# A change to a kernel

A Trainium2 kernel in Tile. Each change is traced through the code before it is run; then its result is given, and at the end why.

## The inputs

From the reference program:

~~~python
D_MODEL = 1024
BATCH = 1
SEQ = 256
DEPTH = 2
GRID_W = 64
CTX_LEN = 256
N_HEADS = 8
N_KV_HEADS = 2
HEAD_DIM = 128
Q_PER_KV = N_HEADS // N_KV_HEADS
ROPE_THETA = 10000.0
Q_BLOCK = 128
GLA_HEADS = 4
GLA_DK = D_MODEL // 2 // GLA_HEADS
GLA_DV = D_MODEL // GLA_HEADS
GLA_RANK = 16
GLA_TAU = 16.0
GLA_CHUNK = 64
CONV_CH = D_MODEL
CONV_WIDTH = 31
D_FF = -(-8 * D_MODEL // (3 * 256)) * 256
ALPHA = (2.0 * DEPTH) ** 0.25
BETA = (8.0 * DEPTH) ** -0.25
NORM_EPS = 1e-6
ATT_Q = N_HEADS * HEAD_DIM
ATT_KV = N_KV_HEADS * HEAD_DIM
GLA_K = GLA_HEADS * GLA_DK
GLA_V = GLA_HEADS * GLA_DV
N_BRANCH = 3
MEM_SPLITS = (ATT_KV, ATT_KV, GLA_K, GLA_V, 2 * GLA_RANK)
REST_SPLITS = (ATT_Q, GLA_K, GLA_V, 2 * CONV_CH, N_BRANCH * D_MODEL)
MEM_COLS = sum(MEM_SPLITS)
IN_COLS = MEM_COLS + sum(REST_SPLITS)
kernel_name = 'hybrid_gla_conformer_gqa_diffusion_trunk'
_drawn_inputs = setup_inputs
def setup_inputs(seed: int = 0) -> dict:
    key = jax.random.key(seed)
    ks = jax.random.split(key, 27)
    def nrm(i, shape, scale):
        return jax.random.normal(ks[i], shape, jnp.float32) * scale
    D = D_MODEL
    L = DEPTH
    return {
        'x': nrm(0, (BATCH, SEQ, D), 1.0),
        'c': nrm(1, (BATCH, D), 1.0),
        'ctx': nrm(2, (BATCH, CTX_LEN, D), 1.0),
        'c_ctx': nrm(3, (D,), 1.0),
        'w_ada': nrm(4, (L, D, 6 * D), 0.3 * D ** -0.5),
        'b_ada': nrm(5, (L, 6 * D), 0.02),
        'w_in': nrm(6, (L, D, IN_COLS), D ** -0.5),
        'q_norm': 1.0 + nrm(7, (L, HEAD_DIM), 0.02),
        'k_norm': 1.0 + nrm(8, (L, HEAD_DIM), 0.02),
        'w_att_o': nrm(9, (L, ATT_Q, D), ATT_Q ** -0.5),
        'gla_w_a2': nrm(10, (L, 2, GLA_RANK, GLA_K), GLA_RANK ** -0.5),
        'gla_b_a': nrm(11, (L, 2, GLA_K), 0.5),
        'gla_norm': 1.0 + nrm(12, (L, GLA_DV), 0.02),
        'w_gla_o': nrm(13, (L, GLA_V, D), GLA_V ** -0.5),
        'conv_w_dw': nrm(14, (L, CONV_WIDTH, 1, CONV_CH), CONV_WIDTH ** -0.5),
        'conv_b_dw': nrm(15, (L, CONV_CH), 0.02),
        'conv_ln_g': 1.0 + nrm(16, (L, CONV_CH), 0.02),
        'conv_ln_b': nrm(17, (L, CONV_CH), 0.02),
        'w_conv_o': nrm(18, (L, CONV_CH, D), CONV_CH ** -0.5),
        'w_out': nrm(19, (L, D, D), BETA * D ** -0.5),
        'ln1_g': 1.0 + nrm(20, (L, D), 0.02),
        'ln1_b': nrm(21, (L, D), 0.02),
        'w_ff_gate': nrm(22, (L, D, D_FF), D ** -0.5),
        'w_ff_up': nrm(23, (L, D, D_FF), D ** -0.5),
        'w_ff_down': nrm(24, (L, D_FF, D), BETA * D_FF ** -0.5),
        'ln2_g': 1.0 + nrm(25, (L, D), 0.02),
        'ln2_b': nrm(26, (L, D), 0.02),
    }
def setup_inputs(seed=0):
    import zlib
    import numpy as np
    out = dict(_drawn_inputs(seed))
    spreads = {}
    factors = {'ctx': 8.0,
     'c_ctx': 8.0,
     'b_ada': 6.691,
     'q_norm': 8.0,
     'k_norm': 8.0,
     'w_att_o': 7.242,
     'gla_w_a2': 8.0,
     'gla_b_a': 8.0,
     'gla_norm': 28.108,
     'conv_b_dw': 8.0,
     'conv_ln_g': 29.324,
     'conv_ln_b': 28.357}
    for name, (base, spread) in spreads.items():
        noise = np.random.default_rng([zlib.crc32(name.encode()), seed]).standard_normal(out[name].shape)
        drawn = base * np.exp(spread * noise) if base else spread * noise
        out[name] = jnp.asarray(drawn.astype(out[name].dtype))
    for name, factor in factors.items():
        out[name] = (out[name] * factor).astype(out[name].dtype)
    return out
~~~

## The kernel

This version passes the check below. Parts that the changes do not touch are left out, as marked.

~~~python
import math
import numpy as np
import concourse.bacc as bacc
import concourse.bass as bass
import concourse.tile as tile
from concourse import mybir
from concourse.bass_utils import run_bass_kernel_spmd
from concourse.masks import make_identity
F32 = mybir.dt.float32
F32R = mybir.dt.float32r
U8 = mybir.dt.uint8
BF16 = mybir.dt.bfloat16
AF = mybir.ActivationFunctionType
ALU = mybir.AluOpType
AX = mybir.AxisListType
DEPTH = 2
D = 1024
KC = 8
NH = 8
HD = 128
GH = 4
CW = 31
DFF = 2816
FC = DFF // 128
ALPHA = (2.0 * DEPTH) ** 0.25
EPS = 1e-6
QSCALE = 128 ** -0.5
CONV_LAG = (2500, 2500)
EVAC = 400
LATE = 80
NX_GLU, NX_FF = 2, 3
LEVELS = (1, 2, 4, 8, 16, 32, 64)
OFF = {1: 0, 2: 256, 4: 384, 8: 448, 16: 480, 32: 496, 64: 504, 128: 508}
NSUM = 510
FM_KG, FM_QG, FM_R, FM_GA, FM_GG, FM_GATE = 0, 4, 8, 16, 24, 32
C_TAP, C_CB, C_CG, C_CBETA, C_BA, C_GN, C_QN, C_KN, NCOL = 0, 248, 256, 264, 272, 280, 282, 283, 284
def cap(t, off, dims):
    a = t[:]
    return bass.AP(tensor=a.tensor, offset=a.offset + off, ap=[list(a.ap[0])] + [list(d) for d in dims])
def win(y, sel, off):
    return cap(y, sel.start * 271 + off, [[271, sel.stop - sel.start], [1, 256]])
class Trunk:
    BUFS = dict(hl=32, y=8, qt=8, kv=2, g=6, raw=5, whi=3, wlo=2, t4=4, tA=2, tB=4, pt=2, S=3, h1=3, sm=10, sa=8, sg=6, st=4,
                mc=4, cacc=1, jk=1)
    def __init__(self, nc, tc, I, O, pool, psum, cpool):
        self.nc, self.tc, self.I, self.O = nc, tc, I, O
        self.pool, self.psum, self.cpool = pool, psum, cpool
        self.n = 0
        self.fenced = self.lastmm = None
        self.bg = []
        self.ahead = 30
    def nm(self, s):
        self.n += 1
        return f"{s}_{self.n}"
    def T(self, tag, shape, dt=F32, name=None):
        return self.pool.tile(shape, dt, tag=tag, bufs=self.BUFS[tag], name=self.nm(name or tag))
    def pair(self, tag="hl"):
        return self.T(tag, [128, 512], F32R, name="hi"), self.T(tag, [128, 512], F32R, name="lo")
    def PS(self, tag, shape=(128, 512)):
        return self.psum.tile(list(shape), F32, tag=tag, bufs=dict(mm=4, tr=2, sd=2)[tag], name=self.nm(tag))
    def step(self, n=1):
        for _ in range(n):
            for g in self.bg[:2]:
                try:
                    next(g)
                except StopIteration:
                    self.bg.remove(g)
    def rstd(self, out, in_, mul, add, n, tag="sm"):
        nc = self.nc
        t = self.T(tag, [128, 4])
        if mul is None:
            nc.gpsimd.tensor_scalar(out=t[:, :n], in0=in_, scalar1=add, scalar2=None, op0=ALU.add)
        else:
            nc.gpsimd.tensor_scalar(out=t[:, :n], in0=in_, scalar1=mul, scalar2=add, op0=ALU.mult, op1=ALU.add)
        nc.gpsimd.tensor_tensor(out=out, in0=t[:, :n], in1=self.mhalf.to_broadcast([128, n]), op=ALU.pow)
    def split(self, hi, lo, src, eng=None):
        nc = self.nc
        nc.scalar.activation(out=hi, in_=src, func=AF.Copy)
        (eng or nc.vector).tensor_tensor(out=lo, in0=src, in1=hi.bitcast(F32), op=ALU.subtract)
    def wload(self, src, n=1024):
        nc, tc = self.nc, self.tc
        with tc.high_priority(offset=self.ahead):
            raw = self.T("raw", [128, 1024])
            nc.sync.dma_start(out=raw[:, :n], in_=src)
            hi = self.T("whi", [128, 1024], F32R)
            lo = self.T("wlo", [128, 1024], F32R)
            self.split(hi[:, :n], lo[:, :n], raw[:, :n])
        return hi, lo
    def wload_hl(self, src):
        nc = self.nc
        with self.tc.high_priority(offset=self.ahead):
            raw = self.T("raw", [128, 1024])
            nc.sync.dma_start(out=raw, in_=src)
            his, los = [], []
            for kk in range(2):
                hi, lo = self.pair()
                self.split(hi, lo, raw[:, kk * 512:(kk + 1) * 512])
                his.append(hi)
                los.append(lo)
        return his, los
    def evac(self):
        return self.tc.high_priority(offset=EVAC)
    def after(self, i, name):
        self.tc.add_manual_dep(i.ins, name, mybir.DependencyInfo(
            mybir.DependencyClass.NoSync, mybir.DependencyReason.DATA), reason="order")
    def mm(self, *a, **k):
        i = self.nc.tensor.matmul(*a, **k)
        if self.fenced is not None:
            self.after(i, self.fenced)
            self.fenced = None
        self.lastmm = i.ins.name
    def fence(self):
        self.fenced = self.lastmm
    def mm3(self, ps, w, xs, first, last):
        (wh, wl), (xh, xl) = w, xs
        mm = self.mm
        mm(ps, wh, xh, start=first, stop=False)
        mm(ps, wh, xl, start=False, stop=False)
        mm(ps, wl, xh, start=False, stop=last)
    def fm(self, src, ps, mov, m=128):
        hi, lo = self.wload(src, KC * m)
        for k in range(KC):
            s = slice(k * m, (k + 1) * m)
            self.mm3(ps, (hi[:, s], lo[:, s]), mov[k], k == 0, k == KC - 1)
    def tm(self, srcs, stat, tiles, tail, done, pre=None, ncol=512, deep=False):
        pss = [self.PS("mm") for _ in tiles]
        nk = 2 * len(srcs)
        mm = self.mm
        def part(i, t, j, hi, lo):
            o = pss[i][:, :ncol]
            for kk in range(2):
                k = 2 * j + kk
                s = slice(kk * ncol, (kk + 1) * ncol)
                wh, wl = (hi[kk], lo[kk]) if deep and j >= len(srcs) - tail else (hi[:, s], lo[:, s])
                xh, xl = stat(t, k)
                mm(o, xh, wh, start=(k == 0), stop=False)
                mm(o, xh, wl, start=False, stop=False)
                mm(o, xl, wh, start=False, stop=(k == nk - 1))
# ... lines 139 to 156 left out
    def consts(self):
        nc, I, cp = self.nc, self.I, self.cpool
        def C(name, shape, dt=F32):
            return cp.tile(shape, dt, name=name)
# ... lines 161 to 170 left out
        for g in range(2):
            nc.vector.tensor_reduce(out=self.sel[:, g:g + 1], in_=self.ident[:, 16 * g:128:32], op=ALU.add, axis=AX.X)
        self.sc = C("sc", [128, KC, 32])
        self.masks = C("masks", [128, len(LEVELS), 128], U8)
    def load_consts(self):
        nc, I = self.nc, self.I
        mf = self.T("t4", [128, len(LEVELS), 128], name="mf")
        nc.sync.dma_start(out=mf, in_=I["masks"])
        nc.vector.tensor_copy(self.masks, mf)
    def layer_consts(self, l):
        nc, I = self.nc, self.I
        cols = self.cpool.tile([128, NCOL], F32, tag="cols", bufs=1, name=self.nm("cols"))
        nc.sync.dma_start(out=cols, in_=I["cols"][l])
        for a, n in ((C_TAP, 8 * CW), (C_CG, 16), (C_GN, 2)):
            nc.vector.tensor_scalar(out=cols[:, a:a + n], in0=cols[:, a:a + n], scalar1=0.5, scalar2=None,
                                    op0=ALU.mult)
        self.col = cols
        qk = self.T("h1", [128, 2, 128], name="qk")
        nc.sync.dma_start(out=qk, in_=I["qknorm"][l].unsqueeze(0).to_broadcast([128, 2, 128]))
        cs = self.T("t4", [128, 2, 2, 128], name="cs")
# ... lines 191 to 197 left out
    def silu_c(self):
        nc = self.nc
        c = self.T("tB", [128, KC, 32])
        nc.sync.dma_start(out=c, in_=self.I["cc"])
        t = self.T("tB", [128, KC, 32])
        nc.scalar.activation(out=t, in_=c, func=AF.Tanh, scale=0.5)
        nc.vector.tensor_scalar(out=t, in0=t, scalar1=0.5, scalar2=0.5, op0=ALU.mult, op1=ALU.add)
        nc.vector.tensor_tensor(out=self.sc, in0=t, in1=c, op=ALU.mult)
    def ada_head(self, l, res):
        nc, I = self.nc, self.I
# ... lines 208 to 238 left out
    def ada_gen(self, l, r, res):
        nc, I = self.nc, self.I
        ps = self.PS("mm")
        for k in range(KC):
            for hf in range(2):
# ... lines 244 to 246 left out
                for g in range(2):
                    gg = 2 * hf + g
                    nc.tensor.matmul(ps[32 * gg:32 * gg + 32, :], self.sc[:, k, :], raw[:, g * 512:(g + 1) * 512],
                                     start=(k == 0), stop=(k == KC - 1))
            yield
        b = self.T("tB", [128, 512])
        nc.sync.dma_start(out=b, in_=I["b_ada"][l, r - 1])
        m = self.T("tB", [128, 512])
        nc.vector.tensor_tensor(out=m, in0=ps, in1=b, op=ALU.add)
        tr = self.PS("tr", (128, 4, 128))
        for t in range(4):
            nc.tensor.transpose(tr[:, t, :], m[:, t * 128:(t + 1) * 128], self.ident)
        mc = self.T("mc", [128, 32], name="modcol")
        for s in range(2):
# ... lines 261 to 263 left out
        if r == 2:
            for s in range(2):
                nc.vector.tensor_scalar(out=mc[:, s * 16:s * 16 + 8], in0=mc[:, s * 16:s * 16 + 8],
                                        scalar1=1.0, scalar2=None, op0=ALU.add)
        for s in range(2):
            for n in range(2):
                row = 32 * (n + 2 * (r - 1)) + 16 * s
                nc.sync.dma_start(out=self.grow[2 * l + r - 1][s:s + 1, n * 512:(n + 1) * 512], in_=m[row:row + 1, :])
        res[(l, r)] = mc
        yield
    def stats(self, st):
        nc = self.nc
        mv = self.T("sm", [128, 2])
        nc.vector.bn_aggr(out=mv, in_=st)
        rs = self.T("sm", [128, 1])
        self.rstd(rs, mv[:, 1:2], None, EPS, 1)
        return mv, rs
    def modulate(self, xn, s, shc, scc, h, col, ks=range(0, KC, 2)):
        nc = self.nc
        for k2 in ks:
            tr = self.PS("tr", (128, 2, 256))
            for kk in range(2):
                for t in range(2):
                    nc.tensor.transpose(tr[:, kk, t * 128:(t + 1) * 128],
                                        xn[t][(k2 + kk) // 4][:, (k2 + kk) % 4 * 128:((k2 + kk) % 4 + 1) * 128], self.ident)
            for kk in range(2):
                k = k2 + kk
                hi, lo = h(k)
                a = slice(col(k), col(k) + 256)
                t = self.T("h1", [128, 256], name="mt")
                for out in (hi[:, a], t):
                    nc.scalar.activation(out=out, in_=tr[:, kk, :], func=AF.Identity,
                                         scale=scc[:, k:k + 1], bias=shc[:, k:k + 1])
                nc.vector.tensor_tensor(out=lo[:, a], in0=t, in1=hi[:, a].bitcast(F32), op=ALU.subtract)
    def k_proc(self, t, ps, rope):
        nc = self.nc
        kn = self.T("h1", [128, 2, 128], name="kn")
        with self.evac():
            nc.scalar.activation(out=kn, in_=ps[:, :256].rearrange("p (v d) -> p v d", v=2), func=AF.Copy)
            nc.scalar.activation(out=self.v[:, t, :], in_=ps[:, 256:512], func=AF.Copy)
        ss = self.T("sm", [128, 2])
        for v in range(2):
# ... lines 306 to 309 left out
        if rope:
            kr = self.T("h1", [128, 2, 128], name="kr")
            self.roped(kn, kr, self.rope[1][:, t], 2, nc.gpsimd)
            kn = kr
        nc.vector.tensor_tensor(out=kn, in0=kn, in1=rk.unsqueeze(2).to_broadcast([128, 2, 128]), op=ALU.mult)
        with self.tc.high_priority(offset=-LATE):
            tr = self.PS("tr", (128, 2, 128))
            for v in range(2):
                nc.tensor.transpose(tr[:, v, :], kn[:, v, :], self.ident)
            nc.scalar.activation(out=self.kT[:, :, t * 128:(t + 1) * 128], in_=tr, func=AF.Copy,
                                 scale=1.0 if rope else self.col[:, C_KN:C_KN + 1])
    def roped(self, x, c, tab, n, eng):
        eng.tensor_tensor(out=c, in0=x, in1=tab[:, 0:1, :].to_broadcast([128, n, 128]), op=ALU.mult)
        eng.tensor_tensor(out=x, in0=x, in1=tab[:, 1:2, :].to_broadcast([128, n, 128]), op=ALU.mult)
        sw = x.rearrange("p n (i two) -> p n i two", two=2)
        cw = c.rearrange("p n (i two) -> p n i two", two=2)
        eng.tensor_tensor(out=cw, in0=cw, in1=sw[:, :, :, ::-1], op=ALU.add)
    def q_proc(self, t, n, ps, rope):
        nc = self.nc
        ss = self.T("sm", [128, 4])
        sc = self.cpool.tile([128, 4], F32, tag="qsc", bufs=16, name=self.nm("qsc"))
        pv = ps.rearrange("p (h d) -> p h d", h=4)
        qr = self.T("tB", [128, 4, 128], name="qr")
        with self.evac():
            for h in range(4):
# ... lines 335 to 338 left out
            else:
                nc.scalar.activation(out=qr, in_=pv, func=AF.Copy)
        self.rstd(sc, ss, None, HD * EPS, 4)
        qT = self.T("qt", [128, 4, 128], name="qT")
        with self.tc.high_priority(offset=-LATE):
            tr = self.PS("mm" if n else "tr", (128, 4, 128))
            for h in range(4):
                nc.tensor.transpose(tr[:, h, :], qr[:, h, :], self.ident)
            nc.scalar.activation(out=qT, in_=tr, func=AF.Copy, scale=1.0 if rope else self.col[:, C_QN:C_QN + 1])
        self.qT[(t, n)] = (qT, sc)
    def attend(self, st, n, oa, ntok):
# ... lines 350 to 353 left out
        P = {}
        def scores(hh, tt):
            qT, sc = self.qT[(2 * st + tt, n)]
            ps = self.PS("sd")
            nc.tensor.matmul(ps[:, :nk], qT[:, hh, :], self.kT[:, n, ko:512], start=True, stop=True)
            mx = self.T("sa", [128, 1])
            nc.vector.tensor_reduce(out=mx, in_=ps[:, :nk], op=ALU.max, axis=AX.X)
            nb = self.T("sa", [128, 1])
            nc.vector.scalar_tensor_tensor(out=nb, in0=mx, scalar=-1.0, in1=sc[:, hh:hh + 1],
                                           op0=ALU.mult, op1=ALU.mult)
            p = self.T("tA", [128, 512], name="P")
            sm = self.T("sa", [128, 1])
            nc.scalar.activation(out=p[:, :nk], in_=ps[:, :nk], func=AF.Exp, scale=sc[:, hh:hh + 1], bias=nb,
                                 accum_out=sm)
            ri = self.T("sa", [128, 1])
            nc.vector.reciprocal(out=ri, in_=sm)
            nc.vector.tensor_scalar(out=p[:, :nk], in0=p[:, :nk], scalar1=ri, scalar2=None, op0=ALU.mult)
            P[(hh, tt)] = p
        def values(hh, tt):
            h = 4 * n + hh
            t = 2 * st + tt
            p = P.pop((hh, tt))
            tr = self.PS("tr", (128, 4, 128))
            for c in range(nkc):
                nc.tensor.transpose(tr[:, c, :], p[:, c * 128:(c + 1) * 128], self.ident)
            pt = self.T("pt", [128, 4, 128], name="pt")
            nc.scalar.activation(out=pt[:, :nkc], in_=tr[:, :nkc, :], func=AF.Copy)
            po = self.PS("sd", (128, 128))
            for c in range(nkc):
                nc.tensor.matmul(po, self.v[:, ko // 128 + c, n * 128:(n + 1) * 128],
                                 pt[:, c, :], start=(c == 0), stop=(c == nkc - 1))
            cpg = 512 // ntok
            hi, lo = oa[h // cpg]
            a = (h % cpg) * 256 + t * 128
            self.split(hi[:, a:a + 128], lo[:, a:a + 128], po)
        units = [(hh, tt) for hh in range(4) for tt in range(2)]
        for i, u in enumerate(units + [None]):
            if u:
                scores(*u)
            if i:
                values(*units[i - 1])
            if i % 2 == 0 and i:
                yield
    def gla_prep(self, h):
        nc = self.nc
        ea = [self.T("tB", [128, 512], name="ea") for _ in range(2)]
        sums = [self.T("t4", [128, 2, NSUM], name="sums") for _ in range(2)]
        w2 = self.T("h1", [128, 2, 128], name="w2")
        nc.sync.dma_start(out=w2[:32], in_=self.I["w2"][self.l, h])
        for d in range(2):
            ps = self.PS("sd")
            nc.tensor.matmul(ps, w2[:32, d, :], self.glrT, start=True, stop=True)
            b = self.col[:, C_BA + d * 4 + h:C_BA + d * 4 + h + 1]
            nc.scalar.activation(out=ea[d], in_=ps, func=AF.Abs, bias=b)
            for s in range(2):
                nc.vector.tensor_scalar(out=sums[s][:, d, 0:256], in0=ps[:, s * 256:(s + 1) * 256], scalar1=b,
                                        scalar2=0.0, op0=ALU.add, op1=ALU.min)
        for d in range(2):
            nc.scalar.activation(out=ea[d], in_=ea[d], func=AF.Exp, scale=-1.0)
        for d in range(2):
            nc.scalar.activation(out=ea[d], in_=ea[d], func=AF.Ln, bias=1.0)
        for s in (1, 0):
            for d in range(2):
                g = sums[s][:, d, 0:256]
                nc.vector.tensor_tensor(out=g, in0=g, in1=ea[d][:, s * 256:(s + 1) * 256], op=ALU.subtract)
            for lev in LEVELS:
                a, n = OFF[lev], 256 // lev
                nc.vector.tensor_tensor(out=sums[s][:, :, a + n:a + n + n // 2], in0=sums[s][:, :, a:a + n:2],
                                        in1=sums[s][:, :, a + 1:a + n:2], op=ALU.add)
            nc.scalar.activation(out=sums[s], in_=sums[s], func=AF.Exp, scale=1.0 / 16)
        return sums
    def gla_head(self, h, kq, vg, og, last, me):
        nc = self.nc
        W = 256
        E = self.gla_prep(h)
        yield
        while self.bg[0] is not me[0]:
            yield
        X, at = {}, {}
        order = (1, 0)
        for s in order:
            X[s] = self.T("kv", [128, 4, W], name="X")
            nc.scalar.activation(out=cap(X[s], W, [[2 * W, 2], [1, W]]),
                                 in_=kq[s][:, 0:1, :].to_broadcast([128, 2, W]), func=AF.Copy)
            if last and s == 1:
                continue
            nc.vector.tensor_tensor(out=cap(X[s], 2 * W, [[-2 * W, 2], [1, W]]), in0=E[s][:, :, 0:W],
                                    in1=kq[s][:, 1:2, :].to_broadcast([128, 2, W]), op=ALU.mult)
            at[s] = self.T("h1", [128, 2, 128], name="at")
            ps = self.PS("sd", (128, 2, 128))
            for c in range(2):
                a = slice(c * 128, (c + 1) * 128)
                nc.tensor.matmul(ps[:, c, :], kq[s][:, 0, a], kq[s][:, 1, a], start=True, stop=True)
            nc.vector.scalar_tensor_tensor(out=at[s], in0=ps, scalar=2.0,
                                           in1=self.ident.unsqueeze(1).to_broadcast([128, 2, 128]),
                                           op0=ALU.mult, op1=ALU.mult)
        yield
        for i, lev in enumerate(LEVELS):
            nb = W // (2 * lev)
            for s in order:
                full = not (last and s == 1)
                if full:
# ... lines 456 to 461 left out
                    else:
                        kk = self.T("h1", [128, W], name="kk")
                        dk = [[2 * lev, nb], [2 * W + lev, 2], [1, lev]]
                        nc.scalar.activation(out=cap(kk, 0, [[2 * lev, nb], [lev, 2], [1, lev]]), in_=cap(X[s], W, dk),
                                             func=AF.Copy)
                    for c in range(2):
                        nc.tensor.matmul(ps[:, c, :], kk[:, c * 128:(c + 1) * 128], cap(X[s], c * 128, dims),
                                         start=True, stop=True)
                    nc.vector.copy_predicated(at[s], self.masks[:, i:i + 1, :].to_broadcast([128, 2, 128]), ps)
                o = OFF[lev]
# ... lines 472 to 487 left out
        S = {}
        for s in order:
            need = [(0, 0), (1, 1)] if s == 0 else [(0, 0), (0, 1), (1, 1), (1, 0)]
            tr = self.PS("tr", (128, 4, 128))
            for i, (d, c) in enumerate(need):
                nc.tensor.transpose(tr[:, i, :], X[s][:, 1 + 2 * d, c * 128:(c + 1) * 128], self.ident)
            kt = self.T("tB", [128, 4, 128], name="kt")
            nc.scalar.activation(out=kt[:, :len(need)], in_=tr[:, :len(need)], func=AF.Copy)
            before = {}
            if s == 0:
                before[(0, 0)], before[(1, 1)] = S[0], S[1]
            for r in range(len(need) // 2):
                up = self.PS("sd", (128, 2, 256))
                for d in range(2):
                    i = r if d == 0 else len(need) // 2 + r
                    c = need[i][1]
                    nc.tensor.matmul(up[:, d, :], kt[:, i, :], vg[s][:, c, :], start=True, stop=True)
                    new = self.T("S", [128, 256], name="S")
                    old = before.get((d, c))
                    if old is None:
                        nc.scalar.activation(out=new, in_=up[:, d, :], func=AF.Copy)
                    else:
                        e = E[s][:, d, NSUM - 2 + c:NSUM - 1 + c]
                        nc.vector.scalar_tensor_tensor(out=new, in0=old, scalar=e, in1=up[:, d, :],
                                                       op0=ALU.mult, op1=ALU.add)
                    nx = c + 1 if d == 0 else c - 1
                    if 0 <= nx < 2:
# ... lines 515 to 521 left out
            for c in range(2):
# ... lines 523 to 528 left out
                for i, (l, r) in enumerate(ops):
                    nc.tensor.matmul(ps[:, :256], l, r, start=(i == 0), stop=(i == len(ops) - 1))
                on = self.T("h1", [128, 256], name="on")
                ss = self.T("sg", [128, 1])
                nc.scalar.activation(out=on, in_=ps[:, :256], func=AF.Square, accum_out=ss)
                rs = self.T("sg", [128, 1])
                self.rstd(rs, ss, 1.0 / 256, EPS, 1, "sg")
                nc.scalar.activation(out=on, in_=ps[:, :256], func=AF.Copy, scale=rs)
                for e in range(2):
                    nc.tensor.transpose(tr[:, e, c, :], on[:, e * 128:(e + 1) * 128], self.ident)
            for e in range(2):
                o = og[2 * h + e] if not last else og[h]
                a = slice(s * W, (s + 1) * W) if not last else slice(e * W, (e + 1) * W)
                nc.scalar.activation(out=o[:, a], in_=tr[:, e].rearrange("p c t -> p (c t)"), func=AF.Copy,
                                     scale=self.col[:, C_GN + e:C_GN + e + 1])
            yield
    def conv_gen(self, ys, grp, ntok, hl):
# ... lines 546 to 548 left out
        for ci in range(cpg):
            k = grp * cpg + ci
            tap = lambda t: self.col[:, C_TAP + k * CW + t:C_TAP + k * CW + t + 1]
            cb = self.col[:, C_CB + k:C_CB + k + 1]
            sel = slice(0, 2) if cpg == 1 else slice(ci, ci + 1)
            n = 2 if cpg == 1 else 1
            acc = self.T("cacc", [128, n, 256], name="acc")
            nc.vector.tensor_scalar(out=acc, in0=win(y, sel, 0), scalar1=tap(0), scalar2=cb,
                                    op0=ALU.mult, op1=ALU.add)
            order = [t for t in range(1, CW) if t != 15] + [15]
            for i, t in enumerate(order):
# ... lines 560 to 570 left out
    def csum_v(self, ntok):
        return self.csum.rearrange("p (s t) -> p s t", t=256)[:, :ntok // 256, :]
# ... lines 573 to 629 left out
    def post_load(self, t, xsrc, tags):
        u = [self.T(g, [128, 512], name="u") for g in tags]
        for n in range(2):
            self.nc.sync.dma_start(out=u[n], in_=xsrc[t][:, n * 512:(n + 1) * 512])
        return u, self.T("st", [128, 2, 6])
    def post_a(self, us, n, ps, fs, gate):
        nc = self.nc
        u, st = us
        nc.vector.scalar_tensor_tensor(out=ps, in0=ps, scalar=fs, in1=gate[:, n * 512:(n + 1) * 512],
                                       op0=ALU.mult, op1=ALU.mult)
        nc.vector.scalar_tensor_tensor(out=u[n], in0=u[n], scalar=ALPHA, in1=ps, op0=ALU.mult, op1=ALU.add)
        nc.vector.bn_stats(out=st[:, n, :], in_=u[n])
# ... lines 642 to 663 left out
    def out_phase(self, srcs, stat, tiles, fs, l, lni, xsrc, xdst, nxt, hook):
        nc, I = self.nc, self.I
# ... lines 666 to 670 left out
        for st in range(len(tiles) // 2):
            ts = tiles[2 * st:2 * st + 2]
            gate = self.T("t4", [128, 1024], name="gate")
            nc.sync.dma_start(out=gate, in_=self.grow[2 * l + lni][st:st + 1, :].to_broadcast([128, 1024]))
            tags = ("qt", "qt", "qt", "qt") if lni == 0 else ("tA", "tA", "pt", "pt")
            us = {t: self.post_load(t, xsrc, tags[2 * i:2 * i + 2]) for i, t in enumerate(ts)}
            for n in range(2):
                def done(i, t, ps):
                    self.post_a(us[t], n, ps, fs, gate)
                    if n == 1:
                        self.post_b(t, us[t], ln, xdst, nxt, "g" if st == 0 and lni == 0 else "tB")
                deep = n == 1 and len(tiles) == 2
                self.tm(srcs[n], stat, ts, tail=4 if deep else 2, done=done, deep=deep)
                if st == 1 and n == 0:
                    hook()
    def run(self):
        nc, tc, I, O = self.nc, self.tc, self.I, self.O
# ... lines 688 to 691 left out
        for t in range(4):
# ... lines 693 to 697 left out
            for n in range(2):
                nc.sync.dma_start(out=x[n], in_=I["x"][t][:, n * 512:(n + 1) * 512])
                nc.vector.bn_stats(out=st[:, n, :], in_=x[n])
            mv, rs = self.stats(st)
# ... lines 702 to 714 left out
    def mixer_in(self, l, xn, mod):
        h = [self.pair() for _ in range(KC)]
        mc = mod.pop((l, 0))
        def prep(s, ks=range(0, KC, 2)):
            self.modulate([xn[2 * s], xn[2 * s + 1]], s, mc[:, s * 16:s * 16 + 8],
                          mc[:, s * 16 + 8:s * 16 + 16], lambda k: h[k], lambda k: s * 256, ks)
        return h, prep
    def layer(self, l, xn, mod, x0, x1, x2, mgd):
        nc, tc, I = self.nc, self.tc, self.I
        last = l == DEPTH - 1
        tiles = [0, 1] if last else [0, 1, 2, 3]
# ... lines 726 to 732 left out
        def step(n=1):
            if ada:
                try:
                    next(ada[0])
                except StopIteration:
                    ada.pop(0)
            self.step(n)
        def movs(units):
            return [(units[k // cpg][0][:, (k % cpg) * ntok:(k % cpg + 1) * ntok],
                     units[k // cpg][1][:, (k % cpg) * ntok:(k % cpg + 1) * ntok])
                    for k in range(len(units) * cpg)]
        def group(src, g, mov, sl=None):
            ps = self.PS("mm")
            for ci in range(cpg):
                if sl is None:
                    self.fm(src(g * cpg + ci), ps[:, ci * ntok:(ci + 1) * ntok], mov)
                else:
                    self.fm(src(g * cpg + ci), ps[:, sl], [(a[:, sl], b[:, sl]) for a, b in mov])
                step()
            return ps
        def staged(first, total, prep, body):
            for st in range(2):
                if st:
                    prep(st)
                for g in range(first):
                    sl = slice(st * 256, st * 256 + 256)
                    body(g, sl, sl)
            for g in range(first, total):
                body(g, slice(0, 512), None)
# ... lines 762 to 768 left out
        self.csum = self.cpool.tile([128, 512], F32, tag="csum", bufs=1, name=self.nm("csum"))
        def glu(g, sl, only):
            pg = group(wfm(FM_GG), g, hx, only)
            ss = slice(sl.start // 256, sl.stop // 256)
            v = lambda t: t.rearrange("p (s t) -> p s t", t=256)[:, ss, :]
            if len(ys) <= g:
                y = self.T("y", [128, 557], name="y")
                nc.gpsimd.memset(cap(y, 0, [[271, 3], [1, 15]]), 0.0)
                ys.append(y)
            yv = win(ys[g], ss, 15)
            with self.evac():
                nc.scalar.activation(out=yv, in_=v(pg), func=AF.Tanh, scale=0.5)
            pa = group(wfm(FM_GA), g, hx, only)
            with self.evac():
                nc.vector.scalar_tensor_tensor(out=yv, in0=yv, scalar=1.0, in1=v(pa), op0=ALU.add, op1=ALU.mult)
            if sl.stop == 512:
                with tc.high_priority(offset=-CONV_LAG[l]):
                    for _ in self.conv_gen(ys, g, ntok, hl_cv):
                        pass
        attn = []
        def kv(pre=None):
            self.kT = self.T("kv", [128, 2, 512], name="kT")
            self.v = self.T("kv", [128, 4, 256], name="v")
            self.tm([I["wkv"][l, j] for j in range(4)], stat, [0, 1, 2, 3], tail=1 if pre else 2,
                    done=lambda i, t, ps: self.k_proc(t, ps, t < 2), pre=pre)
        def start(j):
            for s in range(2):
                prep1(s, (2 * j,))
            for _ in range(5):
                next(self.ada0, None)
        def qkv():
            if last:
                prep1(1)
                kv()
            for n in range(2):
                self.tm([I["wq"][l, n, j] for j in range(4)], stat, tiles, tail=2,
                        done=lambda i, t, ps: self.q_proc(t, n, ps, t < 2))
                for st in range(ntok // 256):
                    a = self.attend(st, n, oa, ntok)
                    self.bg.append(a)
                    attn.append(a)
        self.qT = {}
        oa = [pair() for _ in range(ng)]
        if l == 0:
            kv(start)
            self.ahead = 3000
            self.load_consts()
        for g in range(ng):
            if g == NX_GLU:
                qkv()
            glu(g, slice(0, 512), None)
        pg = self.PS("mm")
        self.fm(I["wglr"][l], pg[:32, :], h, m=32)
        self.glrT = self.cpool.tile([32, 512], F32, tag="glrT", bufs=1, name=self.nm("glrT"))
        nc.scalar.activation(out=self.glrT, in_=pg[:32, :], func=AF.Copy)
        og = [self.T("qt", [128, 512], name="og") for _ in range(ng)]
        heads = []
        def gla_in(hd):
            self.fence()
            kq = [self.T("g", [128, 2, 256], name="kq") for s in range(2)]
            vg = [self.T("g", [128, 2, 256], name="vg") for s in range(2)]
            ps = self.PS("mm")
            self.fm(I["wfm"][l, FM_KG + hd], ps, h)
            for s in range(2):
                with self.evac():
                    nc.scalar.activation(out=kq[s][:, 0, :], in_=ps[:, s * 256:(s + 1) * 256], func=AF.Copy)
            step()
            ps = self.PS("mm")
            self.fm(I["wfm"][l, FM_QG + hd], ps[:, :ntok], hx)
            for s in range(ntok // 256):
                with self.evac():
                    nc.scalar.activation(out=kq[s][:, 1, :], in_=ps[:, s * 256:(s + 1) * 256], func=AF.Copy, scale=QSCALE)
            step()
            ws = [self.wload(I["wvg"][l, hd, j]) for j in range(2)]
            for t in range(4):
                ps = self.PS("mm", (128, 256))
                for k in range(KC):
                    hi, lo = ws[k // 4]
                    s = slice(k % 4 * 256, (k % 4 + 1) * 256)
                    xh, xl = stat(t, k)
                    self.mm(ps, xh, hi[:, s], start=(k == 0), stop=False)
                    self.mm(ps, xh, lo[:, s], start=False, stop=False)
                    self.mm(ps, xl, hi[:, s], start=False, stop=(k == KC - 1))
                with self.evac():
                    nc.scalar.activation(out=vg[t // 2][:, t % 2, :], in_=ps, func=AF.Copy)
                if t % 2:
                    step()
            me = []
            g = self.gla_head(hd, kq, vg, og, last, me)
            me.append(g)
            self.bg.append(g)
            heads.append(g)
        gla_in(0)
        def branch(i, src, wy, gates, mid=None):
            mov = movs(src)
            out = []
            for g in range(ng):
                if mid and g == ng // 2:
                    mid()
                if gates is None:
                    pg = group(wfm(FM_GATE + 8 * (0, 2, 1)[i]), g, hx)
                    th = self.T("tA", [128, 512], name="tg")
                    with self.evac():
                        nc.scalar.activation(out=th, in_=pg, func=AF.Tanh, scale=0.5)
                else:
                    th = gates[g]
                if i:
                    old = self.T("pt", [128, 512], name="mgold")
                    nc.sync.dma_start(out=old, in_=mgd[i - 1][g])
                py = group(lambda c: I["wbr"][l, wy, c], g, mov)
                p = self.T("tB", [128, 512], name="mgp")
                with self.evac():
                    nc.vector.scalar_tensor_tensor(out=p, in0=th, scalar=1.0, in1=py, op0=ALU.add, op1=ALU.mult)
                if i:
                    nc.gpsimd.tensor_tensor(out=p, in0=p, in1=old, op=ALU.add)
                if i < 2:
                    nc.sync.dma_start(out=mgd[i][g], in_=p)
                else:
                    hi, lo = pair()
# ... lines 888 to 890 left out
        def finish(gens):
            while any(g in self.bg for g in gens):
                self.step()
# ... lines 894 to 899 left out
        def mid():
            finish(heads[:1])
            gla_in(2)
        branch(0, oa, 0, None, mid)
        sg, ogs = [], []
        def gates():
            for g in range(ng):
                pg = group(wfm(FM_GATE + 8), g, hx)
                th = self.T("y", [128, 557], name="sg")
                tv = cap(th, 0, [[1, 512]])
                with self.evac():
                    nc.scalar.activation(out=tv, in_=pg, func=AF.Tanh, scale=0.5)
                sg.append(tv)
        def outs():
            for g in range(ng):
                pr = group(wfm(FM_R), g, hx)
                t = self.T("hl" if last else "tA", [128, 512], name="rs")
                with self.evac():
                    nc.scalar.activation(out=t, in_=pr, func=AF.Tanh, scale=0.5)
                    nc.vector.scalar_tensor_tensor(out=t, in0=t, scalar=1.0, in1=pr, op0=ALU.add, op1=ALU.mult)
                ogs.append(t)
                if not last:
                    gated(g)
        def gated(g):
            t = ogs[g]
            nc.vector.tensor_tensor(out=t, in0=t, in1=og[g], op=ALU.mult)
            ogs[g] = pair()
            self.split(*ogs[g], t)
# ... lines 928 to 948 left out
        def tok(units):
            def f(t, k):
                o = (k % cpg) * ntok + t * 128
                return units[k // cpg][0][:, o:o + 128], units[k // cpg][1][:, o:o + 128]
            return f
# ... lines 954 to 956 left out
        def prep2(s):
            if not h2:
                h2.extend(pair() for _ in range(ng))
            self.modulate([xm.pop(2 * s), xm.pop(2 * s + 1)], s, mc[:, s * 16 + 8:s * 16 + 16],
                          mc2[:, s * 16:s * 16 + 8], lambda k: h2[k // cpg],
                          lambda k: (k % cpg) * ntok + s * 256)
# ... lines 963 to 970 left out
        def ffn(g, sl, only):
            pg = group(lambda c: I["wff"][l, 0, c], g, mov, only)
            th = self.T("tA", [128, 512], name="fth")
            nc.scalar.activation(out=th[:, sl], in_=pg[:, sl], func=AF.Tanh, scale=0.5)
            nc.vector.scalar_tensor_tensor(out=th[:, sl], in0=th[:, sl], scalar=1.0, in1=pg[:, sl], op0=ALU.add,
                                           op1=ALU.mult)
            pu = group(lambda c: I["wff"][l, 1, c], g, mov, only)
# ... lines 978 to 993 left out
            hi, lo = act[g]
            self.split(hi[:, sl], lo[:, sl], th[:, sl])
        if last:
            for g in range(FC // cpg):
                ffn(g, slice(0, 512), None)
        else:
            staged(NX_FF, FC // cpg, prep2, ffn)
        while ada:
            step()
        def next_in():
            self.nexth = self.mixer_in(l + 1, xn, mod)
            self.nexth[1](0)
        self.out_phase([[I["wdown"][l, n, j] for j in range(FC // 2)] for n in range(2)], tok(act), tiles, 0.5,
                       l, 1, x1, x2, None if last else xn, next_in)
def rope_tables():
    t = np.arange(256)
    row = (t // 64).astype(np.float32)
    col = (t % 64).astype(np.float32)
    inv = (np.float32(10000.0) ** (-np.arange(0, 64, 2, dtype=np.float32) / np.float32(64))).astype(np.float32)
    ang = np.concatenate([row[:, None] * inv, col[:, None] * inv], axis=-1).astype(np.float32)
    c, s = np.cos(ang).astype(np.float32), np.sin(ang).astype(np.float32)
    ce = np.repeat(c, 2, axis=1)
    se = np.stack([s, -s], axis=-1).reshape(256, 128)
    cs = np.stack([ce, se], axis=1).reshape(2, 128, 2, 128)
    return np.ascontiguousarray(cs.transpose(1, 0, 2, 3))
def level_masks():
    j = np.arange(128)[:, None]
    i = np.arange(128)[None, :]
    m = [((j // (2 * s) == i // (2 * s)) & (j // s != i // s)) for s in LEVELS]
    return np.ascontiguousarray(np.stack(m, axis=1).astype(np.float32))
def pack(x, c, ctx, c_ctx, w_ada, b_ada, w_in, q_norm, k_norm, w_att_o, gla_w_a2, gla_b_a, gla_norm, w_gla_o,
         conv_w_dw, conv_b_dw, conv_ln_g, conv_ln_b, w_conv_o, w_out, ln1_g, ln1_b, w_ff_gate, w_ff_up, w_ff_down,
         ln2_g, ln2_b):
    L = DEPTH
    f = lambda a: np.ascontiguousarray(a)
    def fmaj(w, m=128):
        l, k, n = w.shape
        return f(w.reshape(l, k // 128, 128, n // m, m).transpose(0, 3, 2, 1, 4).reshape(l, n // m, 128, k // 128 * m))
    def tmaj(w, n=512):
        l, k, nn = w.shape
        kk = 1024 // n
        return f(w.reshape(l, k // (128 * kk), kk, 128, nn // n, n).transpose(0, 4, 1, 3, 2, 5)
                 .reshape(l, nn // n, k // (128 * kk), 128, 1024))
    col = lambda a, n: a.reshape(L, n, 128).transpose(0, 2, 1)
    taps = conv_w_dw.reshape(L, CW, 8, 128).transpose(0, 3, 2, 1).reshape(L, 128, 8 * CW)
    cols = np.concatenate([
        taps, col(conv_b_dw, 8), col(conv_ln_g, 8), col(conv_ln_b, 8),
        gla_b_a.reshape(L, 2, 4, 128).transpose(0, 3, 1, 2).reshape(L, 128, 8),
        col(gla_norm, 2), q_norm.reshape(L, 128, 1), k_norm.reshape(L, 128, 1)], axis=2)
    w2 = np.zeros((L, 4, 32, 2, 128), np.float32)
    a2 = gla_w_a2.reshape(L, 2, 16, 4, 128).transpose(1, 0, 3, 2, 4)
    w2[:, :, :16, 0], w2[:, :, 16:, 1] = a2[0], a2[1]
    cc = np.concatenate([np.broadcast_to(a.reshape(8, 128).T[:, :, None], (128, 8, 16)) for a in (c, c_ctx)], axis=2)
    w0 = f(w_ada[:, :, :2048].reshape(L, 4, 2, 128, 2, 4, 256).transpose(0, 5, 1, 3, 2, 4, 6).reshape(L, 4, 4, 128, 1024))
    b0 = f(np.broadcast_to(b_ada[:, :2048].reshape(L, 1, 2, 8, 128).transpose(0, 4, 1, 2, 3), (L, 128, 2, 2, 8)))
    b = np.broadcast_to(b_ada.reshape(L, 3, 4, 1, 512), (L, 3, 4, 32, 512)).reshape(L, 3, 128, 512)
    fm_cols = np.concatenate([np.arange(512, 1024), np.arange(3104, 3616), np.arange(3616, 4640),
                              np.arange(4640, 5664), np.arange(5664, 6688), np.arange(6688, 9760)])
    return {
        "x": f(np.concatenate([x[0], ctx[0]], axis=0).reshape(4, 128, D)),
        "cc": f(cc), "w_ada": f(w_ada[:, :, 2048:]), "w_ada0": w0, "b0": b0, "b_ada": f(b[:, 1:]),
        "masks": level_masks(), "cossin": rope_tables(), "cols": f(cols), "w2": w2,
        "qknorm": f(np.stack([q_norm, k_norm], axis=1)),
        "lnrows": f(np.stack([ln1_g, ln1_b, ln2_g, ln2_b], axis=1)),
        "wfm": fmaj(w_in[:, :, fm_cols]),
        "wkv": tmaj(w_in[:, :, 0:512])[:, 0], "wvg": tmaj(w_in[:, :, 1024:2048], 256),
        "wglr": fmaj(w_in[:, :, 2048:2080], 32)[:, 0], "wq": tmaj(w_in[:, :, 2080:3104]),
        "wbr": f(np.stack([fmaj(w_att_o), fmaj(w_gla_o), fmaj(w_conv_o)], axis=1)),
        "wout": tmaj(w_out), "wff": f(np.stack([fmaj(w_ff_gate), fmaj(w_ff_up)], axis=1)), "wdown": tmaj(w_ff_down),
    }
def kernel(**inputs):
    arrays = pack(**{k: np.asarray(v) for k, v in inputs.items()})
    nc = bacc.Bacc("TRN2", target_bir_lowering=False, num_devices=1)
    I = {k: nc.dram_tensor("in_" + k, a.shape, mybir.dt.from_np(a.dtype), kind="ExternalInput").ap()
         for k, a in arrays.items()}
    O = {"out": nc.dram_tensor("out_x", (2, 128, D), F32, kind="ExternalOutput").ap()}
    with tile.TileContext(nc) as tc:
        with tc.tile_pool(name="cp", bufs=1) as cpool, tc.tile_pool(name="sb", bufs=1) as pool, \
                tc.tile_pool(name="ps", bufs=1, space=bass.MemoryType.PSUM) as psum:
            Trunk(nc, tc, I, O, pool, psum, cpool).run()
    r = run_bass_kernel_spmd(nc, [{"in_" + k: a for k, a in arrays.items()}], core_ids=[0])
    return r.results[0]["out_x"].reshape(1, 256, D)
~~~

## The check

Each version is built for the chip and then run in the instruction-level simulator with its race detector on. The run must end, and the outputs must be finite and agree with the reference within bounds. A version can fail by a data race, a semaphore race, a deadlock, NaN or inf, wrong values, a read of memory that it has not written, or a refusal by the build. The simulator fills memory that was never written with NaN and refuses most reads of bytes that still belong to an earlier tile. Tile gives a tile its slot at its first write; tiles of one tag take their slots in the order in which the code first writes them, while other ready work may be reordered; a deadlock over slots is found when the kernel is built.

## Change 1, to the kernel above

~~~diff
--- before.py
+++ after.py
@@ -33,7 +33,7 @@
 OFF = {1: 0, 2: 256, 4: 384, 8: 448, 16: 480, 32: 496, 64: 504, 128: 508}
 NSUM = 510
 FM_KG, FM_QG, FM_R, FM_GA, FM_GG, FM_GATE = 0, 4, 8, 16, 24, 32
-C_TAP, C_CB, C_CG, C_CBETA, C_BA, C_GN, C_QN, C_KN, NCOL = 0, 248, 256, 264, 272, 280, 282, 283, 284
+C_TAP, C_CB, C_CG, C_CBETA, C_BA, C_GN, C_QN, C_KN, C_M1, C_M2, NCOL = 0, 248, 256, 264, 272, 280, 282, 283, 284, 285, 286
 def cap(t, off, dims):
     a = t[:]
     return bass.AP(tensor=a.tensor, offset=a.offset + off, ap=[list(a.ap[0])] + [list(d) for d in dims])
@@ -398,11 +398,15 @@
         nc = self.nc
         ea = [self.T("tB", [128, 512], name="ea") for _ in range(2)]
         sums = [self.T("t4", [128, 2, NSUM], name="sums") for _ in range(2)]
-        w2 = self.T("h1", [128, 2, 128], name="w2")
-        nc.sync.dma_start(out=w2[:32], in_=self.I["w2"][self.l, h])
+        w = self.T("h1", [128, 2, 128], name="w2raw")
+        nc.sync.dma_start(out=w[:, 0, :], in_=self.I["w2"][self.l, h])
+        nc.scalar.activation(out=w[:, 1, :].bitcast(F32R), in_=w[:, 0, :], func=AF.Copy)
+        w2 = self.T("h1", [128, 256], F32R, name="w2")
+        nc.vector.scalar_tensor_tensor(out=w2[:, :128], in0=w[:, 1, :], scalar=self.col[:, C_M1:C_M1 + 1],
+                                       in1=w[:, 0, :], op0=ALU.mult, op1=ALU.add)
         for d in range(2):
             ps = self.PS("sd")
-            nc.tensor.matmul(ps, w2[:32, d, :], self.glrT, start=True, stop=True)
+            nc.tensor.matmul(ps, w2[64 * d:64 * d + 64, :128], self.glrT[64 * d:64 * d + 64, :], start=True, stop=True)
             b = self.col[:, C_BA + d * 4 + h:C_BA + d * 4 + h + 1]
             nc.scalar.activation(out=ea[d], in_=ps, func=AF.Abs, bias=b)
             for s in range(2):
@@ -818,9 +822,12 @@
                 qkv()
             glu(g, slice(0, 512), None)
         pg = self.PS("mm")
-        self.fm(I["wglr"][l], pg[:32, :], h, m=32)
-        self.glrT = self.cpool.tile([32, 512], F32, tag="glrT", bufs=1, name=self.nm("glrT"))
-        nc.scalar.activation(out=self.glrT, in_=pg[:32, :], func=AF.Copy)
+        self.fm(I["wglr"][l], pg, h)
+        self.glrT = self.cpool.tile([128, 512], F32R, tag="glrT", bufs=1, name=self.nm("glrT"))
+        gh = self.T("tB", [128, 512], name="glrh")
+        nc.scalar.activation(out=gh.bitcast(F32R), in_=pg, func=AF.Copy)
+        nc.vector.scalar_tensor_tensor(out=self.glrT, in0=gh, scalar=self.col[:, C_M2:C_M2 + 1], in1=pg,
+                                       op0=ALU.mult, op1=ALU.add)
         og = [self.T("qt", [128, 512], name="og") for _ in range(ng)]
         heads = []
         def gla_in(hd):
@@ -1036,13 +1043,16 @@
                  .reshape(l, nn // n, k // (128 * kk), 128, 1024))
     col = lambda a, n: a.reshape(L, n, 128).transpose(0, 2, 1)
     taps = conv_w_dw.reshape(L, CW, 8, 128).transpose(0, 3, 2, 1).reshape(L, 128, 8 * CW)
+    row = np.arange(128) % 64
+    lows = np.broadcast_to(-np.stack([row // 16 == 1, row // 32 == 1], axis=1).astype(np.float32), (L, 128, 2))
     cols = np.concatenate([
         taps, col(conv_b_dw, 8), col(conv_ln_g, 8), col(conv_ln_b, 8),
         gla_b_a.reshape(L, 2, 4, 128).transpose(0, 3, 1, 2).reshape(L, 128, 8),
-        col(gla_norm, 2), q_norm.reshape(L, 128, 1), k_norm.reshape(L, 128, 1)], axis=2)
-    w2 = np.zeros((L, 4, 32, 2, 128), np.float32)
-    a2 = gla_w_a2.reshape(L, 2, 16, 4, 128).transpose(1, 0, 3, 2, 4)
-    w2[:, :, :16, 0], w2[:, :, 16:, 1] = a2[0], a2[1]
+        col(gla_norm, 2), q_norm.reshape(L, 128, 1), k_norm.reshape(L, 128, 1), lows], axis=2)
+    w2 = np.zeros((L, 4, 2, 4, 16, 128), np.float32)
+    w2[:, :, :, :3] = gla_w_a2.reshape(L, 2, 16, 4, 128).transpose(0, 3, 1, 2, 4)[:, :, :, None]
+    w2 = w2.reshape(L, 4, 128, 128)
+    glr = np.concatenate([2048 + 16 * d + np.arange(16) for d in (0, 0, 0, 0, 1, 1, 1, 1)])
     cc = np.concatenate([np.broadcast_to(a.reshape(8, 128).T[:, :, None], (128, 8, 16)) for a in (c, c_ctx)], axis=2)
     w0 = f(w_ada[:, :, :2048].reshape(L, 4, 2, 128, 2, 4, 256).transpose(0, 5, 1, 3, 2, 4, 6).reshape(L, 4, 4, 128, 1024))
     b0 = f(np.broadcast_to(b_ada[:, :2048].reshape(L, 1, 2, 8, 128).transpose(0, 4, 1, 2, 3), (L, 128, 2, 2, 8)))
@@ -1057,7 +1067,7 @@
         "lnrows": f(np.stack([ln1_g, ln1_b, ln2_g, ln2_b], axis=1)),
         "wfm": fmaj(w_in[:, :, fm_cols]),
         "wkv": tmaj(w_in[:, :, 0:512])[:, 0], "wvg": tmaj(w_in[:, :, 1024:2048], 256),
-        "wglr": fmaj(w_in[:, :, 2048:2080], 32)[:, 0], "wq": tmaj(w_in[:, :, 2080:3104]),
+        "wglr": fmaj(w_in[:, :, glr])[:, 0], "wq": tmaj(w_in[:, :, 2080:3104]),
         "wbr": f(np.stack([fmaj(w_att_o), fmaj(w_gla_o), fmaj(w_conv_o)], axis=1)),
         "wout": tmaj(w_out), "wff": f(np.stack([fmaj(w_ff_gate), fmaj(w_ff_up)], axis=1)), "wdown": tmaj(w_ff_down),
     }
~~~

### Trace

1. The diff, hunk by hunk.
 - Constants: `C_M1 = 284`, `C_M2 = 285`, and `NCOL` goes from 284 to 286. The `cols` tile grows by 8 bytes.
 - `gla_prep`: one `h1` tile `w2` becomes two, `w` ([128, 2, 128] F32) and `w2` ([128, 256] F32R). One DMA, one ScalarE copy and one VectorE op fill them. The matmul takes 64-row slices at partitions 0 and 64.
 - `layer`: `wglr` goes through `fm` with m=128 into all of `pg`. `glrT` becomes [128, 512] F32R, and a new `tB` tile `gh` holds the rounded copy.
 - `pack`: two mask columns, a 128-row `w2`, and a repeated column index `glr`.

2. Host layout. `lows` has shape (L, 128, 2) and is appended last, so column 284 is -1 where `row // 16 == 1` and column 285 is -1 where `row // 32 == 1`, with `row` taken mod 64. `layer_consts` loads `I["cols"][l]` whole. Its printed halving loop covers 0..247, 256..271 and 280..281, so 284 and 285 stay untouched there. Lines 191 to 197 are left out.
 The array `w2` is (L, 4, 2, 4, 16, 128), and copies 0..2 get (L, 4, 2, 1, 16, 128), which broadcasts. After the reshape, row 64d+16j+r holds `gla_w_a2[l, d, r]` for j<3 and zero for j=3.
 `glr` has 128 entries, `fmaj` gives (L, 1, 128, 1024), and `[:, 0]` gives (L, 128, 1024). `fm` loads `KC * 128 = 1024` columns, which agrees.

3. Does the arithmetic give the three-term product? `w[:, 1, :]` holds the rounded w. The VectorE op writes `w + m1*round(w)` into an F32R tile.
 - Rows 0..15 become wh, rows 16..31 w-wh, rows 32..47 wh, rows 48..63 zero.
 - `glrT` rows 0..31 become xh and rows 32..63 become x-xh.
 - The sum over 64 rows is wh·xh + wl·xh + wh·xl + 0·xl.
 The same holds for d=1 at rows 64..127. Compared with the former full product, only wl·xl is missing, as in `mm3`. Values are sound.

4. Operand legality. The matmul has K=64 with both operands starting at partition 64d, M=128 and N=512, which is one PSUM bank. The Trainium skill's TensorE page puts legal row starts at 0/32/64/96. Both operands are F32R.
 The `glrT` op reads `gh` in SBUF and `pg` in PSUM, so it has one PSUM tensor input, and its scalar is a [128, 1] column. No GpSimd op touches PSUM. `gh.bitcast(F32R)` as an output has the same element size. Nothing here is refused.

5. Unwritten bytes. `w[:, 0, :]` is written by the DMA over 128 partitions, and `w[:, 1, :]` by ScalarE in full. Only `w2[:, :128]` is written, and only `w2[64 * d:64 * d + 64, :128]` is read. `pg` is fully written by `fm` over 128 rows. No unwritten read appears.

6. Tag `tB` (4 slots). `gh` is written and then read by one op that follows directly, with no other `tB` tile needed in between, so it leaves once `glrT` is written. `glrT` keeps 2048 bytes per partition. Closed by the single reader of `gh`.

7. Tag `h1` (3 slots; 1024 bytes each, and both new tiles fit). The first write of `w2` is the `scalar_tensor_tensor` whose inputs are `w[:, 1, :]` and `w[:, 0, :]`. So `w` cannot release before `w2` has its slot: the prep now holds two `h1` slots at one moment, where the older code held one. Question: can a prep run while two other `h1` tiles are held?

8. Holders of `h1` inside a head. In layer 0 `last` is False, so `gla_head` writes `at[1]` and `at[0]`, both `h1`, and then reaches `yield`. Each level then writes `kk` (from `h1` on the branch printed) and updates `at[s]` with `copy_predicated`. Both `at` tiles are therefore held from their creation until at least the last level, with the third slot for `kk`.
 In layer 1, `if last and s == 1: continue` leaves only one `at`, so at + w + w2 = 3 fits there.

9. When the next head's prep is traced. `step` advances `self.bg[:2]`, the first two generators. A head runs `E = self.gla_prep(h)` on its first `next`, before the `while self.bg[0] is not me[0]` wait. So the second generator's prep is emitted while the first is mid-way. By hand for layer 0 (`movs` and `group` with ntok=512 fit cpg=1, ng=8):
 - Four attends, each needing five `next` calls, drain two at a time in about 10 steps. The `glu` calls for g=2..7 after `qkv()` give 12 steps, so `bg` is empty by `gla_in(0)`.
 - `gla_in(1)` lies in left-out lines 894 to 899, before `mid` calls `gla_in(2)`. It steps four times (K, Q, t=1, t=3). Head 0 gets its prep on the first, its X and `at` tiles on the second, and goes on into the levels on the third and fourth. Then head 1 is appended.
 - The next step, in the first `group` of `branch(0, ...)`, gives head 0 one more `next` and head 1 its first, which is the prep.

10. Is head 0 still between creating and finishing `at` then? The yields inside the level loop lie in left-out lines 472 to 487. `mid` runs `finish(heads[:1])` after eight more group steps, so head 0 is paced for roughly a dozen `next` calls, which suits a yield per level. If so, head 0 is around its third level.
 For heads 1 and 2, in printed code, `finish(heads[:1])` leaves head 1 first in `bg`, `gla_in(2)` steps it four times, and head 2 is appended.

11. The slots at that moment. `at[1]` and `at[0]` of head 0 hold two, and the new `w` takes the third after the previous `kk` leaves. `w2` needs a fourth.
 - `w` leaves only after the VectorE op that writes `w2`.
 - `at[1]` and `at[0]` leave only after the later levels, whose `kk` tiles are first written after `w2` in the order of the tag.
 `w2` waits for `at`, `at` waits for later `kk` tiles, and those wait behind `w2`. The cycle does not depend on engine timing. In the code before the change, `w2` alone took the third slot and left after its two matmuls, so `kk` could follow.

12. Weighing. Values, shapes, legality and written bytes hold up. The fault is the second `h1` tile against `h1=3` in layer 0, met when the slots are assigned at the build. It rests on a head being among its levels when its successor preps; the yield count there is unseen, but the pacing supports it. The forecast is a deadlock over slots.

Verdict before the run: it deadlocks (chance of passing: 9 in 100).

### Result

The version deadlocked.

~~~text
DeadlockException: Deadlock detected!
Tile cols_2180_10350 (needed by I-10351, InstDMACopy from kernel.py::183) is waiting for a slot of tag 'cols' of pool 'cp' (bufs=1); all of that tag's slots are held by cols_36_175.
Tile X_838_3592 (needed by I-3593, InstActivation from kernel.py::440) is waiting for a slot of tag 'kv' of pool 'sb' (bufs=2); all of that tag's slots are held by X_711_2969, X_714_2977.
Tile w2_761_3240 (needed by I-3241, InstTensorScalarPtr from kernel.py::405) is waiting for a slot of tag 'h1' of pool 'sb' (bufs=3); all of that tag's slots are held by at_712_2972, at_715_2980, w2raw_760_3237.
Tile tg_831_3551 (needed by I-3552, InstActivation from kernel.py::879) is waiting for a slot of tag 'tA' of pool 'sb' (bufs=2); all of that tag's slots are held by tg_764_3276, tg_801_3425.
Tile mm_832_3553 (needed by I-3560, InstMatmult from kernel.py::107) is waiting for a slot of tag 'mm' of pool 'ps' (bufs=4); all of that tag's slots are held by mm_745_3192, mm_765_3278, mm_802_3427, mm_814_3481.
Tile wlo_864_3691 (needed by I-3693, InstTensorTensor from kernel.py::79) is waiting for a slot of tag 'wlo' of pool 'sb' (bufs=2); all of that tag's slots are held by wlo_835_3557, wlo_848_3615.
Tile whi_883_3772 (needed by I-3774, InstActivation from kernel.py::78) is waiting for a slot of tag 'whi' of pool 'sb' (bufs=3); all of that tag's slots are held by whi_834_3556, whi_847_3614, whi_863_3690.
Tile raw_944_4094 (needed by I-4095, InstDMACopy from kernel.py::84) is waiting for a slot of tag 'raw' of pool 'sb' (bufs=5); all of that tag's slots are held by raw_862_3688, raw_882_3770, raw_899_3855, raw_915_3928, raw_918_3934.
If the tiles on a line above must be live at the same time, raise bufs= for their tag or give some of them another tag.
  line 1080, in kernel: with tile.TileContext(nc) as tc:
~~~

## Trying a fix

Step 11 of the trace already found this fault. The message matches it: `w2_761` needs a fourth slot of `h1` (bufs=3), held by `at_712`, `at_715` and `w2raw_760`. The raw tile needs another tag; `tB` serves, since it frees it before the `ea` tiles are written.

~~~diff
--- before.py
+++ after.py
@@ -399,5 +399,5 @@
         ea = [self.T("tB", [128, 512], name="ea") for _ in range(2)]
         sums = [self.T("t4", [128, 2, NSUM], name="sums") for _ in range(2)]
-        w = self.T("h1", [128, 2, 128], name="w2raw")
+        w = self.T("tB", [128, 2, 128], name="w2raw")
         nc.sync.dma_start(out=w[:, 0, :], in_=self.I["w2"][self.l, h])
         nc.scalar.activation(out=w[:, 1, :].bitcast(F32R), in_=w[:, 0, :], func=AF.Copy)
~~~

In `h1` the prep again needs one slot beside the two `at` tiles. In `tB`, `w2raw` is released by the write of `w2`, before the two `ea` tiles are first written, so the peak of two for a prep stays. The tile takes 1024 of a slot's 2048 bytes, so no space is added. What remains is a fault that the deadlock hid, in the rounding to F32R or in the 64-row matmuls; the trace found both sound, so a pass is likely. Chance of passing: 87 in 100.

The patched version passed the check.

The run confirms that the one changed tag cures the deadlock and that no hidden fault fails the check; the patched version was not run on a chip. The rounding, the 64-row matmuls and the layout of change 1 stay. The cost is a claim on `tB`: `w2raw` may wait for an earlier tile there. The `ea` tiles do not wait longer for its slot, since their input comes from matmuls that read `w2`, and `w2raw` has had its last use once `w2` is written.

## Why change 1 failed

The rule that decides the case is that a tile leaves its slot only after its last use. So a source and the tile computed from it need two slots at once if they share a tag. It comes from the rule on slots and from `BUFS`, where `h1=3`. Before the change a single `w2` took the third slot and left after its two matmuls, so the levels' next tiles could follow.

On a chip. The build stops while the instructions are being ordered, so no program exists and nothing reaches a chip.

The trace in hindsight. Step 11 decided the case, and step 9's place for the prep fits the message: 760 lies just under the 764 of `tg_764_3276`, in the first group of `branch(0, ...)`.

Recounted: five `next` calls per attend, 12 steps over `glu` g=2..7, four steps in `gla_in`, and eight group steps before `mid`, all as stated.

Step 10 rested on the left-out yields of the level loop and was a guess; the result settles that both `at` tiles were still held when head 1's prep was traced. Its pace does not fit the message. `X_838` belongs to the next head, which makes its `X` only when it is first in `bg`, and its number follows `mm_832` closely, in the third pass of `branch(0, ...)`. So head 0 was done before `mid`, after about ten `next` calls by the printed steps, where a yield per level would take fourteen. The findings of steps 2 to 5 are supported by the patched version, which keeps those lines except for the tag of `w`. Step 8's fit of layer 1 with both prep tiles in `h1` was not run on its own.

To carry over. When a tile becomes a chain of two tiles of one tag, count the slots that an interleaved generator already holds in that tag at that moment, since the source cannot leave until the second tile has its slot.
